# A change to a kernel

A Trainium2 kernel in Tile for eight cores. Each change is traced through the code before it is run; then its result is given, and at the end why.

## The inputs

From the reference program:

~~~python
D_MODEL = 2048
BATCH = 1
SEQ = 256
DEPTH = 1
CHUNK = 64
M_WIDTH = D_MODEL // 2
R_WIDTH = D_MODEL - M_WIDTH
M_HEADS = 4
M_HEAD_DIM = M_WIDTH // M_HEADS
R_BLOCKS = 8
R_BLOCK_DIM = R_WIDTH // R_BLOCKS
CONV_WIDTH = 4
LRU_C = 8.0
N_GROUPS = 4
EXPERTS_PER_GROUP = 8
N_EXPERTS = N_GROUPS * EXPERTS_PER_GROUP
TOP_K = 2
D_EXPERT = D_MODEL // 4
MOE_BLOCK = 128
EPS = 1e-6
IN_SPLITS = [M_WIDTH, M_WIDTH, M_WIDTH, M_WIDTH, M_HEADS, M_HEADS, R_WIDTH, R_WIDTH]
IN_WIDTH = sum(IN_SPLITS)
kernel_name = 'hybrid_mlstm_rglru_hmoe_block'
_first_inputs = setup_float32
_narrow_inputs = setup_float32
~~~

The reference program's inputs, by name, type and shape, before any split over the cores:

~~~text
x: bfloat16 [1, 256, 2048]
c: bfloat16 [1, 2048]
w_ada: bfloat16 [1, 2048, 12288]
b_ada: bfloat16 [1, 12288]
w_in: bfloat16 [1, 2048, 6152]
b_gates: bfloat16 [1, 8]
conv_qk: bfloat16 [1, 4, 2048]
mh_norm_g: bfloat16 [1, 1024]
lru_conv_w: bfloat16 [1, 4, 1024]
lru_conv_b: bfloat16 [1, 1024]
w_lru_a: bfloat16 [1, 8, 128, 128]
b_lru_a: bfloat16 [1, 1024]
w_lru_x: bfloat16 [1, 8, 128, 128]
b_lru_x: bfloat16 [1, 1024]
lru_lambda: bfloat16 [1, 1024]
lru_norm_g: bfloat16 [1, 1024]
w_out: bfloat16 [1, 2048, 2048]
w_group: bfloat16 [1, 2048, 4]
b_group: bfloat16 [1, 4]
w_router: bfloat16 [1, 2048, 32]
b_router: bfloat16 [1, 32]
w_e_gate: bfloat16 [1, 32, 2048, 512]
w_e_up: bfloat16 [1, 32, 2048, 512]
w_e_down: bfloat16 [1, 32, 512, 2048]
final_g: bfloat16 [2048]
~~~

## The kernel

This version passes the check below. Parts that the changes do not touch are left out, as marked.

~~~python
import numpy as np
from contextlib import ExitStack
from concourse import bass, mybir
BF = mybir.dt.bfloat16
F32 = mybir.dt.float32
I32 = mybir.dt.int32
OP = mybir.AluOpType
AF = mybir.ActivationFunctionType
AX = mybir.AxisListType
A4 = ("core_a", "core_b")
A8 = ("core_a", "core_b", "hbm")
ALL = [list(range(8))]
EPS = 1e-6
LN64 = 4.1588830833596715
def input_shard_spec():
    return {
        "mh_norm_g": (None, A4),
        "lru_conv_w": (None, None, A4),
        "lru_conv_b": (None, A4),
        "b_lru_a": (None, A4),
        "b_lru_x": (None, A4),
        "lru_lambda": (None, A4),
# ... lines 23 to 30 left out
def kernel(tc, ins, outs):
    nc = tc.nc
    V, S, G, T, Y = nc.vector, nc.scalar, nc.gpsimd, nc.tensor, nc.sync
# ... lines 34 to 39 left out
    h4 = pid // 2
    par = pid % 2
    with tc.sbuf_pool(name="cst", bufs=1) as cst, tc.sbuf_pool(name="wring", bufs=11) as wring, \
            tc.sbuf_pool(name="big", bufs=3) as big, tc.sbuf_pool(name="sm", bufs=2) as sm, \
            tc.psum_pool(name="pa", bufs=4) as pa, tc.psum_pool(name="pb", bufs=4) as pb:
        def bank(pool=pb):
            return pool.tile([128, 512], F32, name="bank")
        def wtile():
            return wring.tile([128, 4096], BF, name="w")
        def bigt(dt=BF):
            return big.tile([128, 4096], BF, name="bigt")
        ag1 = cst.tile([128, 8, 4], F32, name="ag1")
        agh = cst.tile([128, 8, 38], F32, name="agh")
        yall = cst.tile([128, 8, 2, 256], BF, name="yall")
        x1all = cst.tile([128, 8, 2, 256], BF, name="x1all")
        lgall = cst.tile([128, 8, 2, 37], F32, name="lgall")
        rs = yall
        fin = x1all
        fss = cst.tile([128, 8, 2], F32, name="fss")
        stream = []
        def dep(inst, other, sync=False):
            tc.add_manual_dep(inst.ins, other.ins.name, mybir.DependencyInfo(mybir.DependencyClass.Sync if sync else mybir.DependencyClass.NoSync, mybir.DependencyReason.DATA), reason="order")
        def bulk1(out, in_, **kw):
            d = Y.dma_start(out=out, in_=in_, **kw)
            if len(stream) >= 4:
                dep(d, stream[-4], True)
            stream.append(d)
        def bulk(out, in_, split, **kw):
            for q in range(4):
                if split == 1 and out.shape[1] == 2:
                    o, i = out[:, q // 2, (q % 2) * 1024:(q % 2 + 1) * 1024], in_[:, q // 2, (q % 2) * 1024:(q % 2 + 1) * 1024]
                else:
                    w = out.shape[1] // 4
                    o, i = out[:, q * w:(q + 1) * w], in_[:, q * w:(q + 1) * w]
                bulk1(o, i, **kw)
        def table(name, after):
            p = S.preload_act_table_set(name)
            if after is not None:
                dep(p, after)
            return p
        cT = cst.tile([128, 16], BF, name="cT")
        Y.dma_start(out=cT[:], in_=ins["c"][0].rearrange("(p a) -> p a", a=16))
        brow = cst.tile([6, 256], BF, name="brow")
        G.dma_start(out=brow[:], in_=ins["b_ada"][0].rearrange("(s r c) -> s r c", s=6, r=8)[:, bass.ds(pid, 1), :].rearrange("s r c -> s (r c)"))
        prow = cst.tile([14, 256], BF, name="prow")
# ... lines 85 to 89 left out
        x_sb = big.tile([128, 2, 2048], BF, name="bigt")
# ... lines 91 to 94 left out
        wada = {}
        def load_ada(s):
            t = wtile()
            v = t[:].rearrange("p (a c) -> p a c", c=256)
            bulk(v, wav[:, :, s, bass.ds(pid, 1), :].rearrange("p a r c -> p a (r c)"), 8)
            wada[s] = v
# ... lines 101 to 103 left out
        wr = cst.tile([128, 2, 36], BF, name="wr")
        bg = cst.tile([1, 8], BF, name="bg")
        brt = cst.tile([1, 36], BF, name="brt")
        fgb = cst.tile([128, 256], BF, name="fgb")
        wlr = cst.tile([128, 2, 2, 128], BF, name="wlr")
        oh = cst.tile([128, 16], F32, name="oh")
        xsh = cst.tile([128, 2, 256], BF, name="xsh")
        wiv = ins["w_in"][0].rearrange("(a p) c -> p a c", p=128)
        c0 = par * 4104
        def load_in(c, cond=None):
            t = wtile()
            v = t[:].rearrange("p (a c) -> p a c", c=256)
            kw = {} if cond is None else dict(cond=cond)
            bulk(v, wiv[:, :, bass.ds(c, 256)], 8, **kw)
            return v
        evn = par < 1
        wA = load_in(h4 * 256 + c0)
        wB = load_in(h4 * 256 + c0 + 1024)
        wg = cst.tile([128, 16, 8], BF, name="wg")
        Y.dma_start(out=wg[:], in_=wiv[:, :, 4096:4104])
        Y.dma_start(out=oh[:], in_=sel_tab[bass.ds(pid, 1), :].rearrange("o c -> (o c)").partition_broadcast(128))
        Y.dma_start(out=bg[:], in_=ins["b_gates"][:])
        Y.dma_start(out=wr[:, :, 0:4], in_=ins["w_group"][0].rearrange("(i p) c -> p i c", p=128))
        Y.dma_start(out=wr[:, :, 4:36], in_=ins["w_router"][0].rearrange("(i p) c -> p i c", p=128))
# ... lines 128 to 131 left out
        wC = load_in(h4 * 256 + 2048, evn)
        wD = load_in(h4 * 256 + 3072, evn)
# ... lines 134 to 142 left out
        wex = []
# ... lines 144 to 155 left out
        idf = cst.tile([128, 128], F32, name="idf")
        G.memset(idf[:], 0.0)
        G.affine_select(out=idf[:], in_=idf[:], compare_op=OP.not_equal, fill=1.0, base=0, pattern=[[-1, 128]], channel_multiplier=1)
        idb = cst.tile([128, 128], BF, name="idb")
        V.tensor_copy(idb[:], idf[:])
        onef = cst.tile([128, 128], F32, name="onef")
        V.memset(onef[:], 1.0)
        oneb = cst.tile([128, 256], BF, name="oneb")
        V.memset(oneb[:], 1.0)
        e6 = cst.tile([6, 6, 2], BF, name="e6")
        V.memset(e6[:], 0.0)
        V.tensor_copy(e6[:, :, 0], idf[0:6, 0:6])
        upf = cst.tile([128, 128], F32, name="upf")
        G.affine_select(out=upf[:], in_=onef[:], compare_op=OP.is_ge, fill=0.0, base=0, pattern=[[1, 128]], channel_multiplier=-1)
        sub = cst.tile([128, 128], BF, name="sub")
        G.affine_select(out=sub[:], in_=oneb[:, 0:128], compare_op=OP.is_gt, fill=0.0, base=0, pattern=[[1, 128]], channel_multiplier=-1)
        neg = cst.tile([128, 128], F32, name="neg")
        V.tensor_scalar(neg[:], upf[:], -1e30, 1e30, OP.mult, OP.add)
        iot = cst.tile([128, 256], BF, name="iot")
        G.iota(iot[:], pattern=[[1, 256]], base=1, channel_multiplier=0, allow_small_or_imprecise_dtypes=True)
        epst = cst.tile([128, 2], F32, name="epst")
        V.memset(epst[:, 0:1], EPS)
        V.memset(epst[:, 1:2], -LN64)
        eps = epst[:, 0:1]
        def rsq(out, ssum, scale, tb=None):
            i = S.activation(out, ssum, AF.Ln, bias=eps, scale=scale)
            if tb is not None:
                dep(i, tb)
            return S.activation(out, out, AF.Exp, scale=-0.5)
        with tc.collective(replica_groups=ALL, sems=11, shared_outs=[ag1[:], agh[:], yall[:], x1all[:], lgall[:], fss[:]]) as cc:
            ct = sm.tile([128, 16], F32, name="ct")
# ... lines 187 to 190 left out
            cs = sm.tile([128, 16], F32, name="cs")
            V.tensor_tensor(cs[:], ct[:], cT[:], OP.mult)
            chl = cst.tile([128, 16, 2], BF, name="chl")
            V.tensor_copy(chl[:, :, 0], cs[:])
            V.tensor_tensor(chl[:, :, 1], cs[:], chl[:, :, 0], OP.subtract)
            mod = cst.tile([128, 6, 2], F32, name="mod")
            def adaln(segs):
                p = bank()
                pv = p[:, 0:24].rearrange("p (s i k) -> p s i k", s=6, i=2)
                for s in segs:
                    for i in range(2):
                        T.matmul(pv[:, s, i, :], brow[:, i * 128:(i + 1) * 128], e6[:, s, :], start=True, stop=False)
                        for a in range(16):
                            T.matmul(pv[:, s, i, :], wada[s][:, a, i * 128:(i + 1) * 128], chl[:, a, :], start=False, stop=(a == 15))
                lo, hi = min(segs), max(segs) + 1
                V.tensor_reduce(mod[:, lo:hi, :].rearrange("p s i -> p (s i)"), pv[:, lo:hi].rearrange("p s i k -> p (s i) k"), AX.X, OP.add)
            ss = cst.tile([128, 2], F32, name="ss")
            rst = cst.tile([128, 2], F32, name="rst")
            sq = big.tile([128, 2, 2048], BF, name="bigt")
# ... lines 210 to 228 left out
            my1 = cst.tile([128, 4], F32, name="my1")
# ... lines 230 to 233 left out
            mx = mxs.enter_context(tc.sbuf_pool(name="mx", bufs=1, reuse_waits="tile"))
            pc = cst.tile([128, 2, 14], F32, name="pc")
# ... lines 236 to 239 left out
            dg = mx.tile([128, 2, 2, 4, 128], BF, name="dg")
# ... lines 241 to 244 left out
            ls = cst.tile([128, 2], F32, name="ls")
            lab = sm.tile([128, 2], F32, name="lab")
# ... lines 247 to 251 left out
            rawA = mx.tile([128, 2, 259], BF, name="rawA")
            rawB = mx.tile([128, 2, 259], BF, name="rawB")
            V.memset(rawA[:, :, 0:3], 0.0)
            V.memset(rawB[:, :, 0:3], 0.0)
            cc.wait_inc(cc.sems[0], inc, acquire=[ag1[:]])
            hnT_t = bigt()
            hnT = hnT_t[:].rearrange("p (a c) -> p a c", c=256)
            for a in range(16):
                r, i = a // 2, a % 2
                if a % 4 != 3:
                    V.tensor_scalar(hnT[:, a], xT[:, a], ag1[:, r, i:i + 1], ag1[:, r, 2 + i:3 + i], OP.mult, OP.add)
                else:
                    S.activation(hnT[:, a], xT[:, a], AF.Identity, bias=ag1[:, r, 2 + i:3 + i], scale=ag1[:, r, i:i + 1])
            for w, raw in ((wA, rawA), (wB, rawB)):
                p = bank()
                for i in range(2):
                    for a in range(16):
                        T.matmul(p[:, i * 256:(i + 1) * 256], w[:, a, i * 128:(i + 1) * 128], hnT[:, a], start=(a == 0), stop=(a == 15))
                V.tensor_copy(raw[:, :, 3:259], p[:].rearrange("p (i c) -> p i c", i=2))
            ysend = cst.tile([128, 2, 256], BF, name="ysend")
            def conv(k, raw, p):
                for i in range(2):
                    for j in range(4):
                        T.matmul(p[:, i * 256:(i + 1) * 256], dg[:, k, i, j, :], raw[:, i, j:j + 256], start=(j == 0), stop=(j == 3))
            with tc.If(evn) as cnd:
                gp = bank()
                for t in range(2):
                    T.matmul(gp[:, t * 8:t * 8 + 8], oneb[0:1, 0:128], bg[0:1, :], start=True, stop=False)
                    for a in range(16):
                        T.matmul(gp[:, t * 8:t * 8 + 8], hnT[:, a, t * 128:(t + 1) * 128], wg[:, a, :], start=False, stop=(a == 15))
                gm = mx.tile([128, 2, 2, 4], F32, name="gm")
                V.tensor_tensor(gm[:].rearrange("p t k c -> p (t k) c"), gp[:, 0:16].rearrange("p (t c) -> p t c", c=4),
                                oh[:, 8:12].unsqueeze(1).broadcast_to([128, 4, 4]), OP.mult)
                gif = mx.tile([128, 2, 2], F32, name="gif")
                V.tensor_reduce(gif[:].rearrange("p t k -> p (t k)"), gm[:].rearrange("p t k c -> p (t k) c"), AX.X, OP.add)
                ig, fg = gif[:, :, 0], gif[:, :, 1]
                lf = mx.tile([128, 2], F32, name="lf")
                ab = mx.tile([128, 2], F32, name="ab")
# ... lines 290 to 302 left out
                F = mx.tile([128, 2], F32, name="F")
                V.tensor_copy(F[:], fp[:, 0:2])
                ac = mx.tile([128, 2], F32, name="ac")
                V.tensor_tensor(ac[:], ig, F[:], OP.subtract)
                acb = mx.tile([128, 2], F32, name="acb")
                V.tensor_scalar(acb[:], ac[:], -LN64, None, OP.add)
                dgA = mx.tile([128, 2, 128], F32, name="dgA")
# ... lines 310 to 312 left out
                for k in range(2):
                    th = mx.tile([128, 512], F32, name=f"th{k}")
                    dep(S.activation(th[:], qp[k][:], AF.Tanh, scale=0.5), tb)
                    qt = mx.tile([128, 2, 256], BF, name=f"qk{k}")
                    V.scalar_tensor_tensor(qt[:].rearrange("p i c -> p (i c)"), th[:], 1.0, qp[k][:], OP.add, OP.mult)
                    qk.append(qt)
                vp = bank()
                for t in range(2):
                    for a in range(16):
                        T.matmul(vp[:, t * 256:(t + 1) * 256], hnT[:, a, t * 128:(t + 1) * 128], wC[:, a, :], start=(a == 0), stop=(a == 15))
                ap = bank()
                for t in range(2):
                    T.matmul(ap[:, t * 128:(t + 1) * 128], onef[:], dgA[:, t], start=True, stop=True)
                zer = mx.tile([128, 256], F32, name="zer")
                V.memset(zer[:], 0.0)
                M = mx.tile([128, 256], F32, name="M")
                V.tensor_tensor_scan(M[:], ap[:, 0:256], zer[:], 0.0, OP.max, OP.max)
                X = mx.tile([128, 3, 128], F32, name="X")
                V.tensor_tensor(X[:, 0], M[:, 0:128], neg[:], OP.add)
                V.tensor_copy(X[:, 1], M[:, 128:256])
                V.tensor_tensor(X[:, 2], M[:, 128:256], neg[:], OP.add)
                E = mx.tile([128, 3, 128], F32, name="E")
                S.activation(E[:, 0:2], X[:, 0:2], AF.Exp, bias=acb[:, 0:1], scale=-1.0)
                S.activation(E[:, 2], X[:, 2], AF.Exp, bias=acb[:, 1:2], scale=-1.0)
                va = mx.tile([128, 2, 257], BF, name="va")
                V.memset(va[:, :, 256:257], 1.0)
# ... lines 339 to 344 left out
                P = mx.tile([128, 3, 128], BF, name="P")
                V.tensor_tensor(P[:].rearrange("p a c -> p (a c)"), sp[:, 0:384], E[:].rearrange("p a c -> p (a c)"), OP.mult)
                mc = mx.tile([128, 2], F32, name="mc")
                dump = mx.tile([128, 128], F32, name="dump")
# ... lines 349 to 351 left out
                em = mx.tile([128, 2], F32, name="em")
                S.activation(em[:], mc[:], AF.Exp, scale=-1.0)
                op_ = bank()
                og = mx.tile([128, 2, 256], F32, name="og")
                gh = mx.tile([128, 2], F32, name="gh")
                V.tensor_scalar(gh[:], pc[:, :, 8], 0.5, None, OP.mult)
                def oproj(i):
                    for a in range(16):
                        T.matmul(op_[:, i * 256:(i + 1) * 256], wD[:, a, i * 128:(i + 1) * 128], hnT[:, a], start=(a == 0), stop=(a == 15))
                    ta = S.activation(og[:, i], op_[:, i * 256:(i + 1) * 256], AF.Tanh, scale=0.5)
                    V.tensor_scalar(og[:, i], og[:, i], 1.0, gh[:, i:i + 1], OP.add, OP.mult)
                    return ta
                oproj(0)
                hn = mx.tile([128, 2, 256], BF, name="hn")
                ssn = mx.tile([128, 2], F32, name="ssn")
                den = mx.tile([128, 2], F32, name="den")
                nps = []
                for t in range(2):
# ... lines 370 to 373 left out
                    else:
                        T.matmul(np_[:, 0:257], P[:, 1], va[:, 0, :], start=True, stop=False)
                        T.matmul(np_[:, 0:257], P[:, 2], va[:, 1, :], start=False, stop=True)
                    dmp = mx.tile([128, 256], F32, name=f"dmp{t}")
                    S.activation(dmp[:], np_[:, 0:256], AF.Square, accum_out=ssn[:, t:t + 1])
                    V.tensor_scalar(den[:, t:t + 1], np_[:, 256:257], em[:, t:t + 1], None, OP.max)
                    V.scalar_tensor_tensor(den[:, t:t + 1], np_[:, 256:257], -1.0, den[:, t:t + 1], OP.mult, OP.max)
                tb = table("natural_log_exp_and_others", oproj(1))
                rd = mx.tile([128, 2], F32, name="rd")
# ... lines 383 to 385 left out
                rn = mx.tile([128, 2], F32, name="rn")
                rsq(rn[:], ssn[:], 1.0 / 256, tb)
                V.tensor_tensor(rn[:], rn[:], rd[:], OP.mult)
                for t in range(2):
# ... lines 390 to 396 left out
            with cnd.Else():
# ... lines 398 to 400 left out
                xr = mx.tile([128, 2, 256], F32, name="th0")
                xrb = mx.tile([128, 2, 256], BF, name="qk0")
# ... lines 403 to 405 left out
                hb = mx.tile([128, 2, 2], F32, name="hb")
                V.tensor_scalar(hb[:], pc[:, :, 10:12], 0.5, None, OP.mult)
                tg = []
                for k in range(2):
                    p = bank()
                    tt = mx.tile([128, 2, 256], F32, name=f"tg{k}")
# ... lines 412 to 416 left out
                aa = mx.tile([128, 2, 256], F32, name="og")
                for i in range(2):
                    V.tensor_scalar(la[:, i], la[:, i], 1.0, ls[:, i:i + 1], OP.add, OP.mult)
                tl_ = mx.tile([128, 2, 256], F32, name="tl")
# ... lines 421 to 424 left out
                ge = mx.tile([128, 2, 256], F32, name="ge")
                gq = mx.tile([128, 2, 256], F32, name="gq")
# ... lines 427 to 440 left out
                ysq = mx.tile([128, 2, 256], BF, name="ysq")
# ... lines 442 to 456 left out
            sc2 = cst.tile([128, 2], F32, name="sc2")
            V.tensor_scalar(sc2[:], mod[:, 4, :], 1.0, None, OP.add)
            xshT = cst.tile([128, 2, 256], F32, name="xshT")
# ... lines 460 to 464 left out
            wrf = cst.tile([128, 2, 36], F32, name="wrf")
            V.tensor_copy(wrf[:], wr[:])
            b8 = cst.tile([1, 36], F32, name="b8")
            V.tensor_scalar(b8[:], brt[:], 0.125, None, OP.mult)
            wsc = cst.tile([128, 2, 36], F32, name="wsc")
            for i in range(2):
                V.tensor_scalar(wsc[:, i], wrf[:, i], sc2[:, i:i + 1], None, OP.mult)
            payh = cst.tile([128, 38], F32, name="payh")
# ... lines 473 to 475 left out
            for i in range(2):
                shb = lt.tile([128, 128], F32, name="shb")
# ... lines 478 to 480 left out
            inch = cc.remote_dma_broadcast_einops(agh[:], payh[:], remote_sem=cc.sems[2], repeat="R p f -> S p R f")
            cc.wait_inc(cc.sems[1], inc, acquire=[yall[:]])
            x1T = cst.tile([128, 2, 256], F32, name="x1T")
            x1b = cst.tile([128, 2, 256], BF, name="x1b")
            sqT = lt.tile([128, 2, 256], F32, name="sqT", bufs=1)
            xsT = lt.tile([128, 2, 256], BF, name="xsT", bufs=1)
# ... lines 487 to 496 left out
            pay = cst.tile([128, 2, 37], F32, name="pay")
# ... lines 498 to 505 left out
            for t in range(2):
                for i in range(2):
                    T.transpose(p2[:].bitcast(BF)[:, t * 256 + i * 128:t * 256 + (i + 1) * 128], xsT[:, i, t * 128:(t + 1) * 128], idb[:])
            S.copy(x1b[:].rearrange("p t c -> p (t c)"), p2[:].bitcast(BF)[:, 0:512])
            inc = cc.remote_dma_broadcast_einops(x1all[:], x1b[:], remote_sem=cc.sems[3], repeat="R p t c -> S p R t c")
            gub = [bank(pa) for _ in range(2)]
            gab = [bank(pa) for _ in range(2)]
            for z_ in gub + gab:
                V.tensor_scalar(z_[:], yall[:, 0].rearrange("p i c -> p (i c)"), 0.0, None, OP.mult)
            cc.wait_inc(cc.sems[2], inch, acquire=[agh[:]])
            lb = lt.tile([128, 36], F32, name="lb", bufs=1)
            V.tensor_reduce(lb[:], agh[:, :, 2:38].rearrange("p r c -> p c r"), AX.X, OP.add)
            cc.wait_inc(cc.sems[4], incl, acquire=[lgall[:]])
            lg = lt.tile([128, 2, 37], F32, name="lg", bufs=1)
            V.tensor_reduce(lg[:].rearrange("p t c -> p (t c)"), lgall[:].rearrange("p r t c -> p (t c) r"), AX.X, OP.add)
            r2 = cst.tile([128, 2], F32, name="r2")
            rsq(r2[:], lg[:, :, 36], 1.0 / 2048)
            L = lt.tile([128, 2, 36], F32, name="L", bufs=1)
            for t in range(2):
                V.scalar_tensor_tensor(L[:, t], lg[:, t, 0:36], r2[:, t:t + 1], lb[:], OP.mult, OP.add)
            gx = lt.tile([128, 2], F32, name="gx", bufs=1)
            V.tensor_reduce(gx[:], L[:, :, 0:4], AX.X, OP.max)
            ge = lt.tile([128, 2, 4], F32, name="gexp", bufs=1)
            V.tensor_tensor(ge[:], L[:, :, 0:4], gx[:].unsqueeze(2).broadcast_to([128, 2, 4]), OP.subtract)
            pen = lt.tile([128, 2, 4], F32, name="pen", bufs=1)
            V.tensor_scalar(pen[:], ge[:], 0.0, -1e30, OP.is_lt, OP.mult)
            S.activation(ge[:], ge[:], AF.Exp)
            Lm = lt.tile([128, 2, 4, 8], F32, name="Lm", bufs=1)
            for t in range(2):
                V.tensor_tensor(Lm[:, t], L[:, t, 4:36].rearrange("p (g e) -> p g e", g=4), pen[:, t].unsqueeze(2).broadcast_to([128, 4, 8]), OP.add)
            m8 = lt.tile([128, 2, 8], F32, name="m8", bufs=1)
            for t in range(2):
                V.max(m8[:, t], Lm[:, t].rearrange("p g e -> p (g e)"))
            sel = lt.tile([128, 2, 32], F32, name="sel", bufs=1)
            ms = lt.tile([128, 2, 4], F32, name="ms", bufs=1)
            msb = lt.tile([128, 2, 4], BF, name="msb", bufs=1)
            tmp = lt.tile([128, 8, 8], F32, name="tmp", bufs=1)
            tmp2 = lt.tile([128, 8, 8], F32, name="tmp2", bufs=1)
# ... lines 544 to 550 left out
            pp = bank()
            T.matmul(pp[:, 0:4], sub[:], msb[:, 0], start=True, stop=True)
            T.matmul(pp[:, 4:8], oneb[:, 0:128], msb[:, 0], start=True, stop=False)
            T.matmul(pp[:, 4:8], sub[:], msb[:, 1], start=False, stop=True)
            T.matmul(pp[:, 8:12], oneb[:, 0:128], msb[:, 0], start=True, stop=False)
            T.matmul(pp[:, 8:12], oneb[:, 0:128], msb[:, 1], start=False, stop=True)
            ci = cst.tile([1, 4], I32, name="ci")
            V.tensor_scalar(ci[:], pp[0:1, 8:12], 1.0, None, OP.max)
            ps_ = lt.tile([128, 2, 4], F32, name="ps_", bufs=1)
            V.scalar_tensor_tensor(ps_[:].rearrange("p t g -> p (t g)"), pp[:, 0:8], 1.0, ms[:].rearrange("p t g -> p (t g)"), OP.add, OP.mult)
            Sel = lt.tile([128, 4, 2, 256], BF, name="Sel", bufs=1)
            Wsl = lt.tile([128, 4, 2, 256], BF, name="Wsl", bufs=1)
            def select(j):
                for t in range(2):
                    V.tensor_scalar(Sel[:, j, t], iot[:], ps_[:, t, j:j + 1], r2[:, t:t + 1], OP.is_equal, OP.mult)
            select(0)
            nm = lt.tile([128, 2], F32, name="nm", bufs=1)
            V.tensor_scalar(nm[:], m8[:, :, 0], -1.0, None, OP.mult)
            Pe = lt.tile([128, 2, 32], F32, name="Pe", bufs=1)
            es = lt.tile([128, 2], F32, name="es", bufs=1)
            gs = lt.tile([128, 2], F32, name="gs", bufs=1)
# ... lines 572 to 578 left out
            ws = lt.tile([128, 2, 4], F32, name="ws", bufs=1)
# ... lines 580 to 582 left out
            V.tensor_tensor(ws[:], ws[:], es[:].unsqueeze(2).broadcast_to([128, 2, 4]), OP.mult)
            cc.wait_inc(cc.sems[3], inc, acquire=[x1all[:]])
            acc = lt.tile([128, 2, 2048], BF, name="acc", bufs=1)
            y0s = lt.tile([128, 4, 2048], BF, name="y0s", bufs=1)
            pcs = lt.tile([128, 4, 2, 128], BF, name="pcs", bufs=1)
            regs, calls = [], []
            for j in range(4):
                cv = T.value_load(ci[0:1, j:j + 1], min_val=1, max_val=256)
                rg = T.shape_register(3 + j)
                mv = T.move_shape([rg], [[(1, cv)]])
                regs.append((rg, mv))
            def dmm(j, o, l, rr_, **kw):
                if j < 0:
                    T.matmul(o, l, rr_, **kw)
                    return
                rg, mv = regs[j]
                m = T.matmul(o.shape_from_register(rg), l, rr_.shape_from_register(rg), **kw)
                tc.add_manual_dep(m.ins, mv.ins.name, mybir.DependencyInfo(mybir.DependencyClass.NoSync, mybir.DependencyReason.DATA), reason="shape")
            def gather(j):
                xg_t = bigt()
                xg = xg_t[:].rearrange("p (a c) -> p a c", c=256)
                for g in range(8):
                    p = gab[g % 2]
                    for k in range(2):
                        for t in range(2):
                            dmm(j or -1, p[:, k * 256:(k + 1) * 256], x1all[:, g, t, k * 128:(k + 1) * 128], Sel[:, j, t, :], start=(t == 0), stop=(t == 1))
                    if g % 2 == 0:
                        V.tensor_tensor(xg[:, 2 * g:2 * g + 2], p[:].rearrange("p (k c) -> p k c", k=2), agh[:, g, 0:2].unsqueeze(2).broadcast_to([128, 2, 256]), OP.add)
                    else:
                        for k in range(2):
                            S.activation(xg[:, 2 * g + k], p[:, k * 256:(k + 1) * 256], AF.Identity, bias=agh[:, g, k:k + 1])
                return xg
            def slotT(j, st, out):
                pt = bank()
                for t in range(2):
                    T.transpose(pt[:].bitcast(BF)[:, t * 128:(t + 1) * 128], Wsl[:, j, t, st * 128:(st + 1) * 128], idb[:])
                V.tensor_copy(out.rearrange("p t c -> p (t c)"), pt[:].bitcast(BF)[:, 0:256])
            def combine(js):
                for t in range(2):
                    for c in range(4):
                        p = bank()
                        for q in js:
                            T.matmul(p[:], pcs[:, q, t, :], y0s[:, q, c * 512:(c + 1) * 512], start=(q == js[0]), stop=(q == js[-1]))
                        V.tensor_tensor(acc[:, t, c * 512:(c + 1) * 512], acc[:, t, c * 512:(c + 1) * 512], p[:], OP.add)
            def seed(p, t, c):
                T.matmul(p[:], idb[:], acc[:, t, c * 512:(c + 1) * 512], start=True, stop=False)
            def down(j, hh, st, y):
                ps4 = [bank() for _ in range(4)]
                for ht in range(4):
                    for c in range(4):
                        T.matmul(ps4[c][:], hh[:, ht, st * 128:(st + 1) * 128], wex[j][4 + ht // 2][:, ht % 2, c * 512:(c + 1) * 512], start=(ht == 0), stop=(ht == 3))
                for c in range(4):
                    if c % 2:
                        V.tensor_copy(y[:, c * 512:(c + 1) * 512], ps4[c][:])
                    else:
                        S.copy(y[:, c * 512:(c + 1) * 512], ps4[c][:])
            G.memset(acc[:], 0.0)
            xgs = {0: gather(0)}
            for j in range(1, 4):
                select(j)
            for j in range(4):
                for t in range(2):
                    V.tensor_scalar(Wsl[:, j, t], iot[:], ps_[:, t, j:j + 1], ws[:, t, j:j + 1], OP.is_equal, OP.mult)
            for j in range(4):
                slotT(j, 0, pcs[:, j])
                xg = xgs.pop(j)
                hh = lt.tile([128, 4, 256], BF, name="hh")
                for ht in range(4):
                    p = gub[ht % 2]
                    for k in range(2):
                        for a in range(16):
                            dmm(j, p[:, k * 256:(k + 1) * 256], wex[j][2 * k + a // 8][:, a % 8, ht * 128:(ht + 1) * 128], xg[:, a, :], start=(a == 0), stop=(a == 15))
                    si = lt.tile([128, 256], F32, name="si")
                    lsilu = S.activation(si[:], p[:, 0:256], AF.Silu)
                    dep(lsilu, tbs)
                    V.tensor_tensor(hh[:, ht], si[:], p[:, 256:512], OP.mult)
                if j < 3:
                    xgs[j + 1] = gather(j + 1)
                call = nc.values_load(ci[0:1, j:j + 1], min_val=1, max_val=256)
                with tc.If(call > 128):
                    y1 = lt.tile([128, 2048], BF, name="y1", bufs=1)
                    down(j, hh, 1, y1)
                    p1 = lt.tile([128, 2, 128], BF, name="p1", bufs=1)
                    slotT(j, 1, p1[:])
                    for t in range(2):
                        for c in range(4):
                            p = bank()
                            T.matmul(p[:], p1[:, t, :], y1[:, c * 512:(c + 1) * 512], start=True, stop=True)
                            V.tensor_tensor(acc[:, t, c * 512:(c + 1) * 512], acc[:, t, c * 512:(c + 1) * 512], p[:], OP.add)
                if j == 3:
                    lastp = gab + gub
                    for c in range(4):
                        seed(lastp[c], 0, c)
                down(j, hh, 0, y0s[:, j])
                if j == 3:
                    for c in range(4):
                        lastp.append(bank())
                        seed(lastp[4 + c], 1, c)
                if j == 1:
                    combine([0, 1])
                elif j == 2:
                    combine([2])
            snd_t = bigt()
            snd = [snd_t[:, 0:2048], snd_t[:, 2048:4096]]
            incr = []
            for t in range(2):
                for c in range(4):
                    p = lastp[t * 4 + c]
                    T.matmul(p[:], pcs[:, 3, t, :], y0s[:, 3, c * 512:(c + 1) * 512], start=False, stop=True)
                    o = snd[t][:, c * 512:(c + 1) * 512]
                    if c % 2:
                        V.tensor_copy(o, p[:])
                    else:
                        S.copy(o, p[:])
                incr.append(cc.remote_dma_broadcast_einops(rs[:, :, t, :], snd[t], remote_sem=cc.sems[5 + t], rearrange="R p (S c) -> S p R c"))
            tbf = table("natural_log_exp_and_others", lsilu)
            x1 = lt.tile([128, 2, 256], F32, name="x1", bufs=1)
            g2b = lt.tile([128, 256], F32, name="g2b", bufs=1)
            p = bank()
# ... lines 702 to 705 left out
            p = bank()
            for i in range(2):
                dgt = lt.tile([128, 128], F32, name="shb")
                V.tensor_scalar(dgt[:], idf[:], mod[:, 5, i:i + 1], None, OP.mult)
                T.matmul(p[:, i * 128:(i + 1) * 128], onef[:], dgt[:], start=True, stop=True)
            V.tensor_copy(g2b[:], p[:, 0:256])
            zb = cst.tile([128, 2, 256], BF, name="zb")
            zs = cst.tile([128, 2], F32, name="zs")
            ob = big.tile([128, 2, 2048], BF, name="bigt")
            ov = outs[0][0].rearrange("(t p) c -> p t c", p=128)
            incs = []
            for t in range(2):
                cc.wait_inc(cc.sems[5 + t], incr[t], acquire=[rs[:, :, t, :]])
                p = bank()
                for r in range(8):
                    T.matmul(p[:, 0:256], idb[:], rs[:, r, t, :], start=(r == 0), stop=(r == 7))
                z = lt.tile([128, 256], F32, name="z")
                V.tensor_tensor(z[:], p[:, 0:256], g2b[:], OP.mult)
                V.tensor_tensor(z[:], z[:], x1[:, t], OP.add)
                dmp = lt.tile([128, 256], F32, name="dmp")
# ... lines 726 to 730 left out
            for t in range(2):
                inc, inc2 = incs[t]
                cc.wait_inc(cc.sems[9 + t], inc2, acquire=[fss[:, :, t:t + 1]])
                fs = lt.tile([128, 1], F32, name="fs")
                V.tensor_reduce(fs[:], fss[:, :, t], AX.X, OP.add)
                fr = lt.tile([128, 1], F32, name="fr")
                rsq(fr[:], fs[:], 1.0 / 2048, tbf)
                cc.wait_inc(cc.sems[7 + t], inc, acquire=[fin[:, :, t, :]])
                for q in range(2):
                    oq = ob[:, t, q * 1024:(q + 1) * 1024]
# ... lines 741 to 744 left out
~~~

## The check

Each version is built for the chip and then run in the instruction-level simulator with its race detector on. The run must end, and the outputs must be finite and agree with the reference within bounds. A version can fail by a data race, a semaphore race, a deadlock, NaN or inf, wrong values, a read of memory that it has not written, or a refusal by the build. The simulator fills memory that was never written with NaN and refuses most reads of bytes that still belong to an earlier tile. Tile gives a tile its slot at its first write; tiles of one tag take their slots in the order in which the code first writes them, while other ready work may be reordered; a deadlock over slots is found when the kernel is built.

## Change 1, to the kernel above

~~~diff
--- before.py
+++ after.py
@@ -129,8 +129,8 @@
         Y.dma_start(out=brt[:, 4:36], in_=ins["b_router"][:])
         Y.dma_start(out=wlr[:, 0], in_=ins["w_lru_a"][0].rearrange("n c d -> c n d"))
         Y.dma_start(out=wlr[:, 1], in_=ins["w_lru_x"][0].rearrange("n c d -> c n d"))
+        wD = load_in(h4 * 256 + 3072, evn)
         wC = load_in(h4 * 256 + 2048, evn)
-        wD = load_in(h4 * 256 + 3072, evn)
         Y.dma_start(out=xsh[:], in_=xv[:, :, bass.ds(pid * 256, 256)])
         load_ada(2)
         load_ada(4)
@@ -262,6 +262,11 @@
                     V.tensor_scalar(hnT[:, a], xT[:, a], ag1[:, r, i:i + 1], ag1[:, r, 2 + i:3 + i], OP.mult, OP.add)
                 else:
                     S.activation(hnT[:, a], xT[:, a], AF.Identity, bias=ag1[:, r, 2 + i:3 + i], scale=ag1[:, r, i:i + 1])
+            gp = bank()
+            for t in range(2):
+                T.matmul(gp[:, t * 8:t * 8 + 8], oneb[0:1, 0:128], bg[0:1, :], start=True, stop=False)
+                for a in range(16):
+                    T.matmul(gp[:, t * 8:t * 8 + 8], hnT[:, a, t * 128:(t + 1) * 128], wg[:, a, :], start=False, stop=(a == 15))
             for w, raw in ((wA, rawA), (wB, rawB)):
                 p = bank()
                 for i in range(2):
@@ -274,11 +279,6 @@
                     for j in range(4):
                         T.matmul(p[:, i * 256:(i + 1) * 256], dg[:, k, i, j, :], raw[:, i, j:j + 256], start=(j == 0), stop=(j == 3))
             with tc.If(evn) as cnd:
-                gp = bank()
-                for t in range(2):
-                    T.matmul(gp[:, t * 8:t * 8 + 8], oneb[0:1, 0:128], bg[0:1, :], start=True, stop=False)
-                    for a in range(16):
-                        T.matmul(gp[:, t * 8:t * 8 + 8], hnT[:, a, t * 128:(t + 1) * 128], wg[:, a, :], start=False, stop=(a == 15))
                 gm = mx.tile([128, 2, 2, 4], F32, name="gm")
                 V.tensor_tensor(gm[:].rearrange("p t k c -> p (t k) c"), gp[:, 0:16].rearrange("p (t c) -> p t c", c=4),
                                 oh[:, 8:12].unsqueeze(1).broadcast_to([128, 4, 4]), OP.mult)
@@ -316,6 +316,15 @@
                     qt = mx.tile([128, 2, 256], BF, name=f"qk{k}")
                     V.scalar_tensor_tensor(qt[:].rearrange("p i c -> p (i c)"), th[:], 1.0, qp[k][:], OP.add, OP.mult)
                     qk.append(qt)
+                op_ = bank()
+                og = mx.tile([128, 2, 256], F32, name="og")
+                gh = mx.tile([128, 2], F32, name="gh")
+                V.tensor_scalar(gh[:], pc[:, :, 8], 0.5, None, OP.mult)
+                for i in range(2):
+                    for a in range(16):
+                        T.matmul(op_[:, i * 256:(i + 1) * 256], wD[:, a, i * 128:(i + 1) * 128], hnT[:, a], start=(a == 0), stop=(a == 15))
+                ta = S.activation(og[:].rearrange("p i c -> p (i c)"), op_[:], AF.Tanh, scale=0.5)
+                tb = table("natural_log_exp_and_others", ta)
                 vp = bank()
                 for t in range(2):
                     for a in range(16):
@@ -332,6 +341,8 @@
                 V.tensor_copy(X[:, 1], M[:, 128:256])
                 V.tensor_tensor(X[:, 2], M[:, 128:256], neg[:], OP.add)
                 E = mx.tile([128, 3, 128], F32, name="E")
+                for i in range(2):
+                    V.tensor_scalar(og[:, i], og[:, i], 1.0, gh[:, i:i + 1], OP.add, OP.mult)
                 S.activation(E[:, 0:2], X[:, 0:2], AF.Exp, bias=acb[:, 0:1], scale=-1.0)
                 S.activation(E[:, 2], X[:, 2], AF.Exp, bias=acb[:, 1:2], scale=-1.0)
                 va = mx.tile([128, 2, 257], BF, name="va")
@@ -351,17 +362,6 @@
                 V.tensor_tensor(mc[:], mc[:], F[:], OP.add)
                 em = mx.tile([128, 2], F32, name="em")
                 S.activation(em[:], mc[:], AF.Exp, scale=-1.0)
-                op_ = bank()
-                og = mx.tile([128, 2, 256], F32, name="og")
-                gh = mx.tile([128, 2], F32, name="gh")
-                V.tensor_scalar(gh[:], pc[:, :, 8], 0.5, None, OP.mult)
-                def oproj(i):
-                    for a in range(16):
-                        T.matmul(op_[:, i * 256:(i + 1) * 256], wD[:, a, i * 128:(i + 1) * 128], hnT[:, a], start=(a == 0), stop=(a == 15))
-                    ta = S.activation(og[:, i], op_[:, i * 256:(i + 1) * 256], AF.Tanh, scale=0.5)
-                    V.tensor_scalar(og[:, i], og[:, i], 1.0, gh[:, i:i + 1], OP.add, OP.mult)
-                    return ta
-                oproj(0)
                 hn = mx.tile([128, 2, 256], BF, name="hn")
                 ssn = mx.tile([128, 2], F32, name="ssn")
                 den = mx.tile([128, 2], F32, name="den")
@@ -378,7 +378,6 @@
                     S.activation(dmp[:], np_[:, 0:256], AF.Square, accum_out=ssn[:, t:t + 1])
                     V.tensor_scalar(den[:, t:t + 1], np_[:, 256:257], em[:, t:t + 1], None, OP.max)
                     V.scalar_tensor_tensor(den[:, t:t + 1], np_[:, 256:257], -1.0, den[:, t:t + 1], OP.mult, OP.max)
-                tb = table("natural_log_exp_and_others", oproj(1))
                 rd = mx.tile([128, 2], F32, name="rd")
                 V.reciprocal(rd[:], den[:])
                 V.tensor_tensor(ssn[:], ssn[:], rd[:], OP.mult)
@@ -508,10 +507,13 @@
                     T.transpose(p2[:].bitcast(BF)[:, t * 256 + i * 128:t * 256 + (i + 1) * 128], xsT[:, i, t * 128:(t + 1) * 128], idb[:])
             S.copy(x1b[:].rearrange("p t c -> p (t c)"), p2[:].bitcast(BF)[:, 0:512])
             inc = cc.remote_dma_broadcast_einops(x1all[:], x1b[:], remote_sem=cc.sems[3], repeat="R p t c -> S p R t c")
-            gub = [bank(pa) for _ in range(2)]
-            gab = [bank(pa) for _ in range(2)]
-            for z_ in gub + gab:
-                V.tensor_scalar(z_[:], yall[:, 0].rearrange("p i c -> p (i c)"), 0.0, None, OP.mult)
+            P8 = [bank(pa) for _ in range(4)] + [bank() for _ in range(4)]
+            for z_ in P8[3:5]:
+                V.tensor_scalar(z_[:], xsT[:].rearrange("p i c -> p (i c)"), 0.0, None, OP.mult)
+            rot = [0]
+            def nxt():
+                rot[0] += 1
+                return P8[5 + rot[0] % 3]
             cc.wait_inc(cc.sems[2], inch, acquire=[agh[:]])
             lb = lt.tile([128, 36], F32, name="lb", bufs=1)
             V.tensor_reduce(lb[:], agh[:, :, 2:38].rearrange("p r c -> p c r"), AX.X, OP.add)
@@ -548,21 +550,23 @@
                 V.tensor_tensor(tmp2[:, 4 * t:4 * t + 4], sel[:, t].rearrange("p (g e) -> p g e", g=4), ohv, OP.mult)
             V.tensor_reduce(ms[:].rearrange("p t g -> p (t g)"), tmp2[:], AX.X, OP.add)
             V.tensor_copy(msb[:], ms[:])
-            pp = bank()
+            pp = nxt()
             T.matmul(pp[:, 0:4], sub[:], msb[:, 0], start=True, stop=True)
             T.matmul(pp[:, 4:8], oneb[:, 0:128], msb[:, 0], start=True, stop=False)
             T.matmul(pp[:, 4:8], sub[:], msb[:, 1], start=False, stop=True)
             T.matmul(pp[:, 8:12], oneb[:, 0:128], msb[:, 0], start=True, stop=False)
             T.matmul(pp[:, 8:12], oneb[:, 0:128], msb[:, 1], start=False, stop=True)
             ci = cst.tile([1, 4], I32, name="ci")
-            V.tensor_scalar(ci[:], pp[0:1, 8:12], 1.0, None, OP.max)
+            V.tensor_scalar(ci[:], pp[0:1, 8:12], 64.0, None, OP.max)
             ps_ = lt.tile([128, 2, 4], F32, name="ps_", bufs=1)
             V.scalar_tensor_tensor(ps_[:].rearrange("p t g -> p (t g)"), pp[:, 0:8], 1.0, ms[:].rearrange("p t g -> p (t g)"), OP.add, OP.mult)
             Sel = lt.tile([128, 4, 2, 256], BF, name="Sel", bufs=1)
             Wsl = lt.tile([128, 4, 2, 256], BF, name="Wsl", bufs=1)
-            def select(j):
-                for t in range(2):
-                    V.tensor_scalar(Sel[:, j, t], iot[:], ps_[:, t, j:j + 1], r2[:, t:t + 1], OP.is_equal, OP.mult)
+            def select(j, after=None):
+                for t in range(2):
+                    i = V.tensor_scalar(Sel[:, j, t], iot[:], ps_[:, t, j:j + 1], r2[:, t:t + 1], OP.is_equal, OP.mult)
+                    if after is not None:
+                        dep(i, after)
             select(0)
             nm = lt.tile([128, 2], F32, name="nm", bufs=1)
             V.tensor_scalar(nm[:], m8[:, :, 0], -1.0, None, OP.mult)
@@ -587,7 +591,7 @@
             pcs = lt.tile([128, 4, 2, 128], BF, name="pcs", bufs=1)
             regs, calls = [], []
             for j in range(4):
-                cv = T.value_load(ci[0:1, j:j + 1], min_val=1, max_val=256)
+                cv = T.value_load(ci[0:1, j:j + 1], min_val=64, max_val=256)
                 rg = T.shape_register(3 + j)
                 mv = T.move_shape([rg], [[(1, cv)]])
                 regs.append((rg, mv))
@@ -602,53 +606,60 @@
                 xg_t = bigt()
                 xg = xg_t[:].rearrange("p (a c) -> p a c", c=256)
                 for g in range(8):
-                    p = gab[g % 2]
+                    p = P8[g % 3]
                     for k in range(2):
                         for t in range(2):
                             dmm(j or -1, p[:, k * 256:(k + 1) * 256], x1all[:, g, t, k * 128:(k + 1) * 128], Sel[:, j, t, :], start=(t == 0), stop=(t == 1))
                     if g % 2 == 0:
-                        V.tensor_tensor(xg[:, 2 * g:2 * g + 2], p[:].rearrange("p (k c) -> p k c", k=2), agh[:, g, 0:2].unsqueeze(2).broadcast_to([128, 2, 256]), OP.add)
+                        last = V.tensor_tensor(xg[:, 2 * g:2 * g + 2], p[:].rearrange("p (k c) -> p k c", k=2), agh[:, g, 0:2].unsqueeze(2).broadcast_to([128, 2, 256]), OP.add)
                     else:
                         for k in range(2):
                             S.activation(xg[:, 2 * g + k], p[:, k * 256:(k + 1) * 256], AF.Identity, bias=agh[:, g, k:k + 1])
-                return xg
+                return xg, last
             def slotT(j, st, out):
-                pt = bank()
+                pt = nxt()
                 for t in range(2):
                     T.transpose(pt[:].bitcast(BF)[:, t * 128:(t + 1) * 128], Wsl[:, j, t, st * 128:(st + 1) * 128], idb[:])
                 V.tensor_copy(out.rearrange("p t c -> p (t c)"), pt[:].bitcast(BF)[:, 0:256])
-            def combine(js):
-                for t in range(2):
+            def combine(js, t, ps, acc_first, stop):
+                for c in range(4):
+                    p = ps[c]
+                    if acc_first:
+                        T.matmul(p[:], idb[:], acc[:, t, c * 512:(c + 1) * 512], start=True, stop=False)
+                    for q in js:
+                        T.matmul(p[:], pcs[:, q, t, :], y0s[:, q, c * 512:(c + 1) * 512], start=(not acc_first and q == js[0]), stop=(stop and q == js[-1]))
+            def evict(o, p, c):
+                if c % 2:
+                    V.tensor_copy(o, p[:])
+                else:
+                    S.copy(o, p[:])
+            def down(j, hh, st, y):
+                if j == 3 and st == 0:
+                    ps4 = P8[5:8] + P8[0:1]
+                    for ht in range(4):
+                        for c in range(4):
+                            T.matmul(ps4[c][:], hh[:, ht, st * 128:(st + 1) * 128], wex[j][4 + ht // 2][:, ht % 2, c * 512:(c + 1) * 512], start=(ht == 0), stop=(ht == 3))
                     for c in range(4):
-                        p = bank()
-                        for q in js:
-                            T.matmul(p[:], pcs[:, q, t, :], y0s[:, q, c * 512:(c + 1) * 512], start=(q == js[0]), stop=(q == js[-1]))
-                        V.tensor_tensor(acc[:, t, c * 512:(c + 1) * 512], acc[:, t, c * 512:(c + 1) * 512], p[:], OP.add)
-            def seed(p, t, c):
-                T.matmul(p[:], idb[:], acc[:, t, c * 512:(c + 1) * 512], start=True, stop=False)
-            def down(j, hh, st, y):
-                ps4 = [bank() for _ in range(4)]
-                for ht in range(4):
+                        evict(y[:, c * 512:(c + 1) * 512], ps4[c], c)
+                else:
                     for c in range(4):
-                        T.matmul(ps4[c][:], hh[:, ht, st * 128:(st + 1) * 128], wex[j][4 + ht // 2][:, ht % 2, c * 512:(c + 1) * 512], start=(ht == 0), stop=(ht == 3))
-                for c in range(4):
-                    if c % 2:
-                        V.tensor_copy(y[:, c * 512:(c + 1) * 512], ps4[c][:])
-                    else:
-                        S.copy(y[:, c * 512:(c + 1) * 512], ps4[c][:])
+                        p = nxt()
+                        for ht in range(4):
+                            T.matmul(p[:], hh[:, ht, st * 128:(st + 1) * 128], wex[j][4 + ht // 2][:, ht % 2, c * 512:(c + 1) * 512], start=(ht == 0), stop=(ht == 3))
+                        evict(y[:, c * 512:(c + 1) * 512], p, c)
             G.memset(acc[:], 0.0)
-            xgs = {0: gather(0)}
+            xg, last0 = gather(0)
             for j in range(1, 4):
-                select(j)
+                select(j, last0)
             for j in range(4):
                 for t in range(2):
-                    V.tensor_scalar(Wsl[:, j, t], iot[:], ps_[:, t, j:j + 1], ws[:, t, j:j + 1], OP.is_equal, OP.mult)
+                    dep(V.tensor_scalar(Wsl[:, j, t], iot[:], ps_[:, t, j:j + 1], ws[:, t, j:j + 1], OP.is_equal, OP.mult), last0)
+            calls = [nc.values_load(ci[0:1, j:j + 1], min_val=64, max_val=256) for j in range(4)]
             for j in range(4):
                 slotT(j, 0, pcs[:, j])
-                xg = xgs.pop(j)
                 hh = lt.tile([128, 4, 256], BF, name="hh")
                 for ht in range(4):
-                    p = gub[ht % 2]
+                    p = P8[3 + ht % 2]
                     for k in range(2):
                         for a in range(16):
                             dmm(j, p[:, k * 256:(k + 1) * 256], wex[j][2 * k + a // 8][:, a % 8, ht * 128:(ht + 1) * 128], xg[:, a, :], start=(a == 0), stop=(a == 15))
@@ -657,53 +668,46 @@
                     dep(lsilu, tbs)
                     V.tensor_tensor(hh[:, ht], si[:], p[:, 256:512], OP.mult)
                 if j < 3:
-                    xgs[j + 1] = gather(j + 1)
-                call = nc.values_load(ci[0:1, j:j + 1], min_val=1, max_val=256)
-                with tc.If(call > 128):
+                    xg, _ = gather(j + 1)
+                with tc.If(calls[j] > 128):
                     y1 = lt.tile([128, 2048], BF, name="y1", bufs=1)
                     down(j, hh, 1, y1)
                     p1 = lt.tile([128, 2, 128], BF, name="p1", bufs=1)
                     slotT(j, 1, p1[:])
                     for t in range(2):
                         for c in range(4):
-                            p = bank()
+                            p = nxt()
                             T.matmul(p[:], p1[:, t, :], y1[:, c * 512:(c + 1) * 512], start=True, stop=True)
                             V.tensor_tensor(acc[:, t, c * 512:(c + 1) * 512], acc[:, t, c * 512:(c + 1) * 512], p[:], OP.add)
                 if j == 3:
-                    lastp = gab + gub
+                    combine([0, 1, 2], 0, P8[1:5], True, False)
+                down(j, hh, 0, y0s[:, j])
+                if j == 2:
                     for c in range(4):
-                        seed(lastp[c], 0, c)
-                down(j, hh, 0, y0s[:, j])
-                if j == 3:
-                    for c in range(4):
-                        lastp.append(bank())
-                        seed(lastp[4 + c], 1, c)
-                if j == 1:
-                    combine([0, 1])
-                elif j == 2:
-                    combine([2])
+                        p = nxt()
+                        for q in range(3):
+                            T.matmul(p[:], pcs[:, q, 1, :], y0s[:, q, c * 512:(c + 1) * 512], start=(q == 0), stop=(q == 2))
+                        V.tensor_tensor(acc[:, 1, c * 512:(c + 1) * 512], acc[:, 1, c * 512:(c + 1) * 512], p[:], OP.add)
             snd_t = bigt()
-            snd = [snd_t[:, 0:2048], snd_t[:, 2048:4096]]
             incr = []
             for t in range(2):
+                ps4 = P8[1:5] if t == 0 else P8[5:8] + P8[0:1]
                 for c in range(4):
-                    p = lastp[t * 4 + c]
+                    p = ps4[c]
+                    if t == 1:
+                        T.matmul(p[:], idb[:], acc[:, t, c * 512:(c + 1) * 512], start=True, stop=False)
                     T.matmul(p[:], pcs[:, 3, t, :], y0s[:, 3, c * 512:(c + 1) * 512], start=False, stop=True)
-                    o = snd[t][:, c * 512:(c + 1) * 512]
-                    if c % 2:
-                        V.tensor_copy(o, p[:])
-                    else:
-                        S.copy(o, p[:])
-                incr.append(cc.remote_dma_broadcast_einops(rs[:, :, t, :], snd[t], remote_sem=cc.sems[5 + t], rearrange="R p (S c) -> S p R c"))
+                    evict(snd_t[:, t * 2048 + c * 512:t * 2048 + (c + 1) * 512], p, c)
+                incr.append(cc.remote_dma_broadcast_einops(rs[:, :, t, :], snd_t[:, t * 2048:(t + 1) * 2048], remote_sem=cc.sems[5 + t], rearrange="R p (S c) -> S p R c"))
             tbf = table("natural_log_exp_and_others", lsilu)
             x1 = lt.tile([128, 2, 256], F32, name="x1", bufs=1)
             g2b = lt.tile([128, 256], F32, name="g2b", bufs=1)
-            p = bank()
+            p = nxt()
             for t in range(2):
                 for i in range(2):
                     T.transpose(p[:, (t * 2 + i) * 128:(t * 2 + i + 1) * 128], x1T[:, i, t * 128:(t + 1) * 128], idf[:])
             V.tensor_copy(x1[:].rearrange("p t c -> p (t c)"), p[:])
-            p = bank()
+            p = nxt()
             for i in range(2):
                 dgt = lt.tile([128, 128], F32, name="shb")
                 V.tensor_scalar(dgt[:], idf[:], mod[:, 5, i:i + 1], None, OP.mult)
@@ -716,7 +720,7 @@
             incs = []
             for t in range(2):
                 cc.wait_inc(cc.sems[5 + t], incr[t], acquire=[rs[:, :, t, :]])
-                p = bank()
+                p = nxt()
                 for r in range(8):
                     T.matmul(p[:, 0:256], idb[:], rs[:, r, t, :], start=(r == 0), stop=(r == 7))
                 z = lt.tile([128, 256], F32, name="z")
~~~

### Trace

1. Hunks in order.
   - The loads of `wD` and `wC` swap places: tag "w", 11 slots, the `stream` chain.
   - The `gp` matmuls move in front of the `wA`/`wB` loop, outside `tc.If(evn)`: pool pb, tag "bank".
   - `op_`, `og`, `gh`, one Tanh and the table preload move in front of `vp`. The `og` scaling moves in front of the Exps, and the old `oproj` goes.
   - `P8` holds four pa banks and four pb banks. `P8[3:5]` are zeroed from `xsT`, and `nxt()` rotates over 5..7.
   - `pp` comes from `nxt()`. The floor of `ci` goes from 1 to 64. `select` takes a dependency.
   - `gather` uses banks 0..2. `combine` and `down` are rewritten, and `evict` is added. `calls` is loaded once for all four j.
   - The sums into `acc`, the final groups, `snd_t` and the tail banks change.

2. Weight loads. Is there a cycle over "w" slots? Both tiles are issued by `load_in(..., evn)`, and both readers, `wD[:, a, ...]` in the `op_` loop and `wC[:, a, :]` in the `vp` loop, sit in the same If. `wD` is now loaded first and read first. The chain `dep(d, stream[-4], True)` points only backward. No reader of either tile needs a load issued later. Closed.

3. `gp` on odd cores. Its operands are `oneb`, `bg`, `wg` and `hnT`. `bg` and `wg` are loaded by `Y.dma_start` with no condition, and `hnT` is written on every core. Odd cores compute it and never read it. Each range has start=True on the bias row; range 0:8 completes before 8:16 starts, so clearing the bank's written-bits loses no partial sum.

4. Does `gp`, held longer, starve pb? Suppose it occupies one of the four slots through the whole If. Three remain for the conv banks, `fp`, `op_`, `vp`, `ap` and `sp`. `op_` is freed by the Tanh, `ap` by the scan and any reader in the left-out lines, `sp` by the product into `P`. The last reader of `vp` lies in left-out lines. The two `np_` banks come after `op_` has gone, leaving a third. The printed lines show no wait cycle.

5. Tables and `og`. The preload of "natural_log_exp_and_others" depends on `ta`, and the Exps of `E` and `em` now follow it. The Trainium skill's ScalarE page says that this set holds both exp and ln, and that cheap functions are in every set, so Exp before or after the preload is served, and the `rsq` with `tb` as well. Could a `th` Tanh come after the preload? It is written ahead of `ta` and needs only the convs; the passing `oproj` Tanh had no table dependency either. That alone closes nothing, but the compiler's own load before each activation, which the skill page describes, does. `og` is filled for 512 columns by one ACTIVATE from `op_`, and both `V.tensor_scalar` on `og[:, i]` read it after that; `gh` is written ahead.

6. Bank ownership. pa has 4 buffers and `P8[0:4]` takes all; pb has 4 and `P8[4:8]` takes all. A later `bank()` from pb would never get a slot. The printed uses after that point, among them `pp`, `slotT`, `down`, the overflow loop, `x1`, `g2b` and the final `p`, are all `nxt()` or banks of `P8`. First writes in pb run `P8[4]` (zeroing), `P8[6]` (`pp`), `P8[7]` (`slotT(0)`), `P8[5]` (overflow `down`). Four tiles, four slots; earlier pb tiles such as `p2` have readers already written above. No printed line needs a ninth bank.

7. Unwritten PSUM columns. `dmm` writes only cv columns of each half, while Silu reads `p[:, 0:256]`. For the expert loop the banks are `P8[3 + ht % 2]`, that is 3 and 4, exactly those zeroed by `P8[3:5]` over 512 columns. The source `xsT` is fully written; finite times 0.0 is zero. For `gather`, j = 0 gives `j or -1` = -1, so full-width matmuls: g = 0, 1, 2 fill banks 0, 1, 2 and g = 7 fills bank 1. Later gathers leave finite old columns there. Tail slots meet zero weights from `is_equal` in `Wsl`. Closed for NaN.

8. Floor 64. A count of 20 gives cv = 64; slots 21..64 have zero `Sel` columns, and after the bias are finite and unweighted. Counts of 65..256 are unchanged, and `call > 128` decides as before. `min_val=64` is met by the `OP.max` with 64.0.

9. Dependencies. `last0` is the V add at g = 6, needing only `Sel[:, 0]`, written by `select(0)` earlier. Selects 1..3 and `Wsl` wait behind it on the same engine; nothing of gather(0) reads them. No cycle.

10. Sums. For t = 0: overflow adds of j = 0..3 go into `acc`, then at j = 3 `combine` starts banks 1..4 with `acc` and adds q = 0, 1, 2; the final loop adds q = 3 with start=False. Does anything start in banks 1..4 between? `down(3, hh, 0, ...)` uses 5, 6, 7, 0, and gather(3) ran at j = 2. The `hh` reads of banks 3 and 4 precede `combine` in the code and are tracked. For t = 1: at j = 2, `p = nxt()` sums q = 0..2 into `acc`; j = 3 adds overflow; the final banks 5, 6, 7, 0 start from `acc` and add q = 3. Each expert appears once. `acc` is cleared by `G.memset`.

11. Rotation. In the non-final `down`, c = 0 and c = 3 share a bank; `evict` of c = 0 is written before the fourth group, so that matmul waits for it. The same holds in the j = 2 loop and the tail, where `x1` may reuse a bank after its `evict`. Interleaved groups in the j = 3 `down` use four distinct banks.

12. Buffers and remote writes. `xg` is rebound only after the `hh` loop has read the old one. `snd_t` is [128, 4096], each send taking 2048 columns just evicted. `rs` aliases `yall`; dropping the zeroing read of `yall` removes a reader. The sends to `sems[5 + t]` still follow `x1all`, and semaphore indices are unaltered. Four `calls` add live registers; nothing printed shows a limit reached.

13. Forecast: no fault follows from the printed lines. The riskiest new access is the full-width Silu read of banks 3 and 4 beyond cv columns, closed by the zeroing of `P8[3:5]`; next is the held t = 0 group in banks 1..4, closed by `ps4 = P8[5:8] + P8[0:1]`. The version should pass; the remaining doubt is slot pressure in pb from left-out lines.

Verdict before the run: it passes the check (chance of passing: 82 in 100).

### Result

The version passed the check.

## Why change 1 passed

A near version read memory that it had not written, or went out of bounds:

~~~text
concourse.bass_interp.WorkerFailure: Worker process crashed during simulation: 1 (exit code 1), 2 (exit code 1), 3 (exit code 1), 4 (exit code 1), 5 (exit code 1), 6 (exit code 1), 7 (exit code 1), 8 (exit code 1)
Worker 1 raised RuntimeError: Attempt to read data for psum tensor bank_1157 (id: 34) accessed memory that's potentially conflicting with
- bank_416 (line 46, id: 4)
(The other workers' errors are in this exception's `raised`, and on stderr.)
~~~

From that version to this one:

~~~diff
--- before.py
+++ after.py
@@ -509,4 +509,6 @@
             inc = cc.remote_dma_broadcast_einops(x1all[:], x1b[:], remote_sem=cc.sems[3], repeat="R p t c -> S p R t c")
             P8 = [bank(pa) for _ in range(4)] + [bank() for _ in range(4)]
+            for z_ in P8[3:5]:
+                V.tensor_scalar(z_[:], xsT[:].rearrange("p i c -> p (i c)"), 0.0, None, OP.mult)
             rot = [0]
             def nxt():
~~~

The easiest place to break is the expert loop's bank pair. `p = P8[3 + ht % 2]` is written by `dmm(j, ...)`, whose shape register limits each half to cv columns, yet `S.activation(si[:], p[:, 0:256], AF.Silu)` and the product with `p[:, 256:512]` read full halves. With cv below 256, the remaining columns come from no matmul of that expert. `for z_ in P8[3:5]:` writes all 512 columns of both banks first, from `xsT`. The start=True matmuls then replace only the columns they address.

The near version differs by this loop alone. Its message refuses a read of `bank_1157` that may still hold `bank_416`: an earlier tile's bytes in a reused slot. The message does not name the reading instruction. The loop that differs touches only banks 3 and 4, and there the Silu and the product are the only printed reads wider than the writes before them, so the refused read is one of these.

Banks 0 to 2 need no zeroing: `j or -1` makes gather(0) full width, and g = 0, 1, 2 fill all three. The rule, that most reads of bytes of an earlier tile are refused, comes from the check and the message.

On a chip. No chip run of this version is shown, and a pass in the simulator leaves that open.

The trace in hindsight. The forecast was right. Step 7 decided it: it named the full-width read beyond cv columns, banks 3 and 4, and the zeroing that closes it. Its banks recount correctly, 7 % 3 = 1 included.

Step 9 is false at "needing only `Sel[:, 0]`": the add at g = 6 also needs `x1all` through its matmuls and `agh` as an operand. The `cc.wait_inc` calls that acquire both are written earlier in the code, so the step's finding of no cycle stands.

Step 5 is false at "needs only the convs": the `th` Tanh also carries a printed dependency on the earlier preload, `dep(S.activation(th[:], qp[k][:], AF.Tanh, scale=0.5), tb)`. That points backward and leaves the step's finding as it was.

Step 6 overstates with "would never get a slot": the last printed use of `P8[4]` is the t = 0 `evict` in the final loop, so a `bank()` first written after that could take its slot. One first written after all four banks of `P8[4:8]` and needed before that would be stuck.

Step 13 is wrong to call the full-width Silu read a new access: the kernel before the change read `gub[ht % 2]` in the same way. What is new is that two banks are zeroed in place of four, and which two.

Step 4 rested on left-out lines for the last reader of `vp`. The pass settles that doubt about pb slots, and the doubt in step 12 about the registers behind `calls`, for the build and the simulator.

To carry over. When a change cuts down which PSUM banks are pre-zeroed, compare each bank's first written width with the width read, and check that every bank first written through a shape register but read in full keeps its zeroing.
